# A change to a kernel

A Trainium2 kernel in Tile for eight cores. Each change is traced through the code before it is run; then its result is given, and at the end why.

## The inputs

From the reference program:

~~~python
D_MODEL = 1024
BATCH = 1
SEQ = 128
DEPTH = 2
DEC_BATCH = 1
DEC_SEQ = 256
PAST_LEN = 128
GRID_W = 64
N_MIXERS = 2
N_ATTN_LAYERS = (DEPTH + 1) // 2
N_FOURIER_LAYERS = DEPTH // 2
N_HEADS = 8
HEAD_DIM = 64
V_DIM = 2 * HEAD_DIM
Q_WIDTH = N_HEADS * 2 * HEAD_DIM
K_WIDTH = N_HEADS * 2 * HEAD_DIM
V_WIDTH = N_HEADS * V_DIM
QKV_WIDTH = Q_WIDTH + K_WIDTH + V_WIDTH
ROPE_BASE = 10000.0
Q_BLOCK = 128
N_FOURIER_GROUPS = 8
FOURIER_GROUP_DIM = D_MODEL // N_FOURIER_GROUPS
N_EXPERT_GROUPS = 4
EXPERTS_PER_GROUP = 8
N_EXPERTS = N_EXPERT_GROUPS * EXPERTS_PER_GROUP
D_EXPERT = 256
TOP_K_IN_GROUP = 2
N_MOD = 6
LN_EPS = 1e-5
DEEPNORM_ALPHA = (2.0 * DEPTH) ** 0.25
DEEPNORM_BETA = (8.0 * DEPTH) ** -0.25
kernel_name = "hybrid_diffattn_fnet_hmoe_diffusion_step"
_drawn_inputs = setup_float32
def setup_float32(seed: int = 0) -> dict:
    key = jax.random.key(0)
    ks = jax.random.split(key, 24)
    f32 = jnp.float32
    d = D_MODEL
    def nrm(k, shape, scale):
        return jax.random.normal(k, shape, f32) * scale
    return {
        "x_prompt": nrm(ks[0], (BATCH, SEQ, d), 1.0),
        "x_sample": nrm(ks[1], (DEC_BATCH, DEC_SEQ, d), 1.0),
        "cache_k": nrm(ks[2], (DEC_BATCH, N_ATTN_LAYERS, PAST_LEN, N_HEADS, 2 * HEAD_DIM), 1.0),
        "cache_v": nrm(ks[3], (DEC_BATCH, N_ATTN_LAYERS, PAST_LEN, N_HEADS, V_DIM), 1.0),
        "c": nrm(ks[4], (DEC_BATCH, d), 1.0),
        "c_ctx": nrm(ks[5], (d,), 1.0),
        "w_ada": nrm(ks[6], (DEPTH, d, N_MOD * d), d ** -0.5),
        "b_ada": nrm(ks[7], (DEPTH, N_MOD * d), 0.02),
        "ln_gain": 1.0 + nrm(ks[8], (DEPTH, 2, d), 0.02),
        "ln_bias": nrm(ks[9], (DEPTH, 2, d), 0.02),
        "w_qkv": nrm(ks[10], (N_ATTN_LAYERS, d, QKV_WIDTH), d ** -0.5),
        "w_attn_out": nrm(ks[11], (N_ATTN_LAYERS, V_WIDTH, d), V_WIDTH ** -0.5 * DEEPNORM_BETA),
        "lambda_q1": nrm(ks[12], (N_ATTN_LAYERS, HEAD_DIM), 0.1),
        "lambda_k1": nrm(ks[13], (N_ATTN_LAYERS, HEAD_DIM), 0.1),
        "lambda_q2": nrm(ks[14], (N_ATTN_LAYERS, HEAD_DIM), 0.1),
        "lambda_k2": nrm(ks[15], (N_ATTN_LAYERS, HEAD_DIM), 0.1),
        "subln_gain": 1.0 + nrm(ks[16], (N_ATTN_LAYERS, V_DIM), 0.02),
        "w_fourier_out": nrm(ks[17], (N_FOURIER_LAYERS, d, d), d ** -0.5 * DEEPNORM_BETA),
        "w_router_group": nrm(ks[18], (DEPTH, d, N_EXPERT_GROUPS), d ** -0.5),
        "w_router_expert": nrm(ks[19], (DEPTH, d, N_EXPERTS), d ** -0.5),
        "w_expert_gate": nrm(ks[20], (DEPTH, N_EXPERTS, d, D_EXPERT), d ** -0.5),
        "w_expert_up": nrm(ks[21], (DEPTH, N_EXPERTS, d, D_EXPERT), d ** -0.5),
        "w_expert_down": nrm(ks[22], (DEPTH, N_EXPERTS, D_EXPERT, d), D_EXPERT ** -0.5 * DEEPNORM_BETA),
    }
def setup_float32(seed=0):
    import zlib
    import numpy as np
    out = dict(_drawn_inputs(seed))
    spreads = {}
    factors = {'lambda_q1': 3.578, 'lambda_q2': 8.0, 'lambda_k2': 3.019, 'subln_gain': 5.857}
    for name, (base, spread) in spreads.items():
        noise = np.random.default_rng([zlib.crc32(name.encode()), seed]).standard_normal(out[name].shape)
        drawn = base * np.exp(spread * noise) if base else spread * noise
        out[name] = __import__('jax').numpy.asarray(drawn.astype(out[name].dtype))
    for name, factor in factors.items():
        out[name] = (out[name] * factor).astype(out[name].dtype)
    return out
def setup_inputs():
    return {k: jnp.asarray(v).astype(jnp.bfloat16) for k, v in setup_float32(0).items()}
~~~

## The kernel

This version passes the check below. Parts that the changes do not touch are left out, as marked.

~~~python
import math
import numpy as np
import ml_dtypes
import concourse.bass as bass
import concourse.tile as tile
from concourse import mybir
F32 = mybir.dt.float32
BF = mybir.dt.bfloat16
ALU = mybir.AluOpType
ACT = mybir.ActivationFunctionType
AX = mybir.AxisListType
G8 = [list(range(8))]
# ... lines 13 to 15 left out
LAM_INIT = 0.8 - 0.6 * math.exp(0.0)
# ... lines 17 to 19 left out
        "w_expert_gate": (None, R8, None, None),
        "w_expert_up": (None, R8, None, None),
        "w_expert_down": (None, R8, None, None),
    }
def _consts():
    b = ml_dtypes.bfloat16
    c = {}
    c["ident"] = np.eye(128).astype(b)
    rot = np.zeros((128, 128))
    cosT = np.zeros((128, 256))
    sinT = np.zeros((128, 256))
    inv = 10000.0 ** (-np.arange(16) / 16.0)
    t = np.arange(256)
    for p in range(128):
        w = p % 64
        axis, r = w // 32, w % 32
        f = r % 16
        pos = (t // 64) if axis == 0 else (t % 64)
        cosT[p] = np.cos(pos * inv[f])
        sinT[p] = np.sin(pos * inv[f])
        if r < 16:
            rot[p, p + 16] = -1.0
        else:
            rot[p, p - 16] = 1.0
    c["rotT"] = rot.T.astype(b)
    c["cs"] = np.concatenate([cosT, sinT], 1).astype(np.float32)
    i = np.arange(128)
    ang = 2 * np.pi * ((i[:, None] * i[None, :]) % 128) / 128
    c["cd"] = np.concatenate([np.cos(ang), -np.sin(ang)], 1).astype(b)
    def seq(S, n):
        k = np.arange(S)
        a = 2 * np.pi * ((k[:, None] * k[None, :]) % S) / S
        sc = 1.0 / math.sqrt(S * 128.0)
        C = (np.cos(a) * sc).reshape(S, 8, 1, n)
        Sn = (np.sin(a) * sc).reshape(S, 8, 1, n)
        return np.concatenate([C, Sn], 2).reshape(S, 8 * 2 * n).astype(b)
    c["seqP"] = seq(128, 16)
    c["seqS"] = seq(256, 32).reshape(8, 2, 16, -1).transpose(0, 2, 1, 3).reshape(256, -1).copy()
    sel = np.zeros((4, 4, 128))
    for j in range(4):
        sel[j, j, :] = 1.0
    c["sel"] = sel.reshape(4, 512).astype(b)
    return c
class Stream:
    pass
def kernel(tc, ins, outs):
    nc = tc.nc
    cst = {k: nc.inline_tensor(v, name="kc_" + k) for k, v in _consts().items()}
    E = mybir.EngineType
# ... lines 69 to 109 stand in the diff
        kw = {} if bufs is None else {"bufs": bufs}
        return W.tile(shape, dt, name=name, tag=tag or name, **kw)
    def ps(tag, shape, dt=F32):
        cnt[0] += 1
        return PS.tile(shape, dt, name=f"ps{cnt[0]}", tag="ps" + tag, bufs=PSB[tag])
    def ld(shape, dt, src, name, tag=None):
        t = sb(shape, dt, name, tag)
        SY.dma_start(out=t[:], in_=src)
        return t
    streams = []
    for name, n, T_, cond in (("P", 16, 128, 0), ("S", 32, 256, 1)):
        s = Stream()
        s.name, s.n, s.T, s.cond, s.nt = name, n, T_, cond, T_ // 128
        streams.append(s)
    SP_, SS = streams
    A.preload_act_table_set("natural_log_exp_and_others")
    paced = []
    def after(d, other):
        tc.add_manual_dep(d.ins, other.ins.name, mybir.DependencyInfo(mybir.DependencyClass.Sync, mybir.DependencyReason.DATA), reason="pace")
    def pdma(out, src):
        d = SY.dma_start(out=out, in_=src)
        if len(paced) >= PACE:
            after(d, paced[-PACE])
        paced.append(d)
        return d
    crow = sb([16, 128], BF, "crow")
    SY.dma_start(out=crow[0:8, :], in_=ins["c_ctx"][:].rearrange("(k p) -> k p", p=128))
# ... lines 137 to 143 stand in the diff
        l, m0, m1 = GRP[ix]
        w = (m1 - m0) * 128
        t = sb([128, 8, w], BF, f"wada{ix}", tag=("wada0", "wada", "wf")[ix])
        kn = 8 if w == 256 else 4
        for k0 in range(0, 8, kn):
            pdma(t[:, k0:k0 + kn, :],
                 ins["w_ada"][l, k0 * 128:(k0 + kn) * 128, bass.ds(pid * w + m0 * 1024, w)].rearrange("(k p) c -> p k c", p=128))
        wada[ix] = t
    ld_ada(0)
# ... lines 153 to 158 stand in the diff
    ld_qkv(0)
    epst = sb([128, 1], F32, "epst")
    V.memset(epst[:], EPS)
    ones = sb([128, 128], BF, "ones")
    V.memset(ones[:], 1.0 / 1024)
    one1 = sb([1, 128], BF, "one1")
    V.memset(one1[:], 1.0)
    def rsqrt(out, v, scale=1.0):
        A.activation(out, v, ACT.Ln, bias=epst[0:v.shape[0], :], scale=scale)
        A.activation(out, out, ACT.Exp, scale=-0.5)
    def gather(out_ap, in_ap, pat, stream, kind="repeat", sizes=None):
        phys = out_ap.to_physical() if isinstance(out_ap, bass.MultiPartitionAP) else out_ap
        with tc.collective(replica_groups=G8, shared_outs=[phys], sems=1, stream=stream) as cc:
# ... lines 172 to 177 stand in the diff
    V.tensor_scalar(sg[:], sg[:], 1.0, None, ALU.add)
    V.reciprocal(sg[:], sg[:])
    V.tensor_tensor(sg[:], crow[:], sg[:], ALU.mult)
    V.tensor_copy(sch[:, 0, :], sg[:])
    V.tensor_tensor(sch[:, 1, :], sg[:], sch[:, 0, :], ALU.subtract)
    pt = ps("S", [128, 2, 16], BF)
    for a in range(2):
        T.transpose(pt[:, a, :], sch[:, a, :], ident[0:16, 0:16])
    scT = sb([128, 2, 2, 8], BF, "scT")
    V.tensor_copy(scT[:].rearrange("p a c k -> p (a c k)"), pt[:].rearrange("p a c -> p (a c)"))
    bT = sb([128, 2, 6, 8], F32, "bT")
    mod = {}
    def ada_mm(ix, tag):
        l, m0, m1 = GRP[ix]
        nl = m1 - m0
        pm = ps(tag, [128, nl, 2, 2])
        for i in range(nl):
            for k in range(8):
                T.matmul(pm[:, i, :, :], lhsT=wada[ix][:, k, i * 128:(i + 1) * 128], rhs=scT[:, :, :, k], start=(k == 0), stop=(k == 7))
        mine = sb([128, nl, 2], F32, f"adam{ix}")
        part = sb([128, nl, 2], F32, f"adap{ix}")
# ... lines 199 to 205 stand in the diff
        l, m0, m1 = GRP[ix]
        nl = m1 - m0
        allm = mod[("all", ix)]
        d = sb([128, 2, nl, 8], F32, f"mod{ix}")
        V.tensor_tensor(
            d[:].rearrange("p c m k -> p c (m k)"), allm[:].rearrange("p r i c -> p c (r i)"),
            bT[:, l, m0:m1, :].rearrange("p m k -> p (m k)").unsqueeze(1).to_broadcast([128, 2, nl * 8]), ALU.add)
        for m in range(m0, m1):
            if m in (1, 4):
                V.tensor_scalar(d[:, :, m - m0, :], d[:, :, m - m0, :], 1.0, None, ALU.add)
            mod[(l, m)] = d[:, :, m - m0, :]
    for s in streams:
        s.xnT = sb([128, 8, s.T], BF, "xnT" + s.name, tag="fH" + s.name)
        s.hT = sb([128, 8, s.T], BF, "hT" + s.name, tag="act" + s.name)
        s.xn = []
    def lnx_stats(s, t):
        st = sb([128, 2, 6], F32, f"bst{s.name}{t}")
        for h in range(2):
            V.bn_stats(st[:, h, :], s.x[:, t, h * 512:(h + 1) * 512])
        mv = sb([128, 2], F32, f"bmv{s.name}{t}")
        V.bn_aggr(mv[:], st[:])
        rs = sb([128, 2], F32, f"brs{s.name}{t}")
        rsqrt(rs[:, 0:1], mv[:, 1:2])
        V.scalar_tensor_tensor(rs[:, 1:2], mv[:, 0:1], -1.0, rs[:, 0:1], ALU.mult, ALU.mult)
        return rs
    def lnx_apply(s, t, rs, tag):
# ... lines 232 to 245 stand in the diff
    cs = ld([128, 2, 256], F32, cst["cs"][:, :].rearrange("p (a t) -> p a t", a=2), "cs")
    rotT = ld([128, 128], BF, cst["rotT"][:, :], "rotT")
# ... lines 248 to 256 stand in the diff
    SY.dma_start(out=rows1[64:65, :], in_=ins["subln_gain"][:, :])
    for s, nm in ((SP_, "x_prompt"), (SS, "x_sample")):
        s.xo = sb([s.n, 1024], BF, "xo" + s.name, tag="fhr" + s.name)
        SY.dma_start(out=s.xo[:], in_=ins[nm][0, bass.ds(pid * s.n, s.n), :])
    ld_ada(1)
    wo = sb([128, 8, 1024], BF, "wo")
    for h0 in range(0, 8, 2):
        pdma(wo[:, h0:h0 + 2, :], ins["w_attn_out"][0, h0 * 128:(h0 + 2) * 128, :].rearrange("(h p) d -> p h d", p=128))
    sel = ld([4, 4, 128], BF, cst["sel"][:, :].rearrange("k (j m) -> k j m", j=4), "sel")
    wrb = sb([128, 2, 8, 36], BF, "wrb")
    for l in range(2):
        SY.dma_start(out=wrb[:, l, :, 0:4], in_=ins["w_router_group"][l, :, :].rearrange("(k p) c -> p k c", p=128))
        SY.dma_start(out=wrb[:, l, :, 4:36], in_=ins["w_router_expert"][l, :, :].rearrange("(k p) c -> p k c", p=128))
    wr = sb([128, 2, 8, 36], F32, "wr")
    wg, wu, wd = [], [], []
    def ld_exp(l):
        wg.append(sb([128, 4, 8, 256], BF, f"wg{l}"))
        wu.append(sb([128, 4, 8, 256], BF, f"wu{l}", tag="wo" if l else "wu0"))
        wd.append(sb([128, 4, 2, 1024], BF, f"wd{l}", tag="wada" if l else None))
        for e in range(4):
            pdma(wg[l][:, e, :, :], ins["w_expert_gate"][l, e, :, :].rearrange("(k p) f -> p k f", p=128))
            pdma(wu[l][:, e, :, :], ins["w_expert_up"][l, e, :, :].rearrange("(k p) f -> p k f", p=128))
        if l == 0:
            ld_ada(2)
# ... lines 281 to 298 stand in the diff
    def bias(l, i):
        o = 32 + (l * 2 + i) * 8
        return gb[:, o:o + 8]
    def modul_x(s):
        for k in range(8):
            sc, sh = mod[(0, 1)][:, s.cond, k:k + 1], mod[(0, 0)][:, s.cond, k:k + 1]
            if k % 4 < 2:
                V.tensor_scalar(s.hT[:, k, :], s.xnT[:, k, :], sc, sh, ALU.mult, ALU.add)
            elif k % 4 == 2:
                P_.tensor_scalar(s.hT[:, k, :], s.xnT[:, k, :], sc, sh, ALU.mult, ALU.add)
            else:
                A.activation(s.hT[:, k, :], s.xnT[:, k, :], ACT.Identity, bias=sh, scale=sc)
    def small():
        lp = sb([1, 2, 64], F32, "lp")
        V.tensor_tensor(lp[:], lam4[:, 0::2, :], lam4[:, 1::2, :], ALU.mult)
        ls = sb([1, 2], F32, "ls")
        V.tensor_reduce(ls[:], lp[:], AX.X, ALU.add)
        le = sb([1, 2], F32, "le")
        A.activation(le[:], ls[:], ACT.Exp)
        lneg = sb([1, 1], F32, "lneg")
        V.scalar_tensor_tensor(lneg[:], le[:, 1:2], -LAM_INIT, le[:, 0:1], ALU.add, ALU.subtract)
        lsp = sb([1, 2], BF, "lsp")
        V.tensor_copy(lsp[:, 0:1], lneg[:])
        V.tensor_tensor(lsp[:, 1:2], lneg[:], lsp[:, 0:1], ALU.subtract)
# ... lines 323 to 328 stand in the diff
        V.tensor_scalar(subg[:], gb[:, 64:65], 1.0 - LAM_INIT, None, ALU.mult)
    def own(s, tag):
        pt = ps(tag, [128, 8, s.n], BF)
        for k in range(8):
            T.transpose(pt[:, k, :], s.xo[:, k * 128:(k + 1) * 128], ident[0:s.n, 0:s.n])
        s.res = sb([128, 8, s.n], F32, "res" + s.name)
        A.copy(s.res[:], pt[:])
    def attn_tile(s, t, tag, on_t):
        nk = s.nk
        mx = sb([128, 2], F32, f"mx{s.name}{t}")
        sm = sb([128, 2], F32, f"sm{s.name}{t}")
        ex = sb([128, 2, nk], BF, f"ex{s.name}{t}", tag=("zb", "t")[t] + s.name)
        pp = []
        for j in range(2):
# ... lines 343 to 353 stand in the diff
        p0 = sb([128, nk], F32, f"p0{s.name}{t}", tag=("z", "h")[t] + s.name)
# ... lines 355 to 380 stand in the diff
        nk = s.nk = s.T if s is SP_ else s.T + 128
# ... lines 382 to 399 stand in the diff
            A.copy(s.kT[:, T_:], pt[:])
            raw = sb([128, 2, T_], BF, "rawqk")
            A.activation(raw[:, 0, :], pq[0][:], ACT.Copy, scale=0.125)
            V.tensor_copy(raw[:, 1, :], pq[1][:])
            t12 = sb([128, 2, 2, T_], F32, "rp", tag="wada0")
            t1, t2 = t12[:, 0, :, :], t12[:, 1, :, :]
            V.scalar_tensor_tensor(t1[:, 0, :], pq[0][:], 0.125, cs[:, 0, :], ALU.mult, ALU.mult)
            V.tensor_tensor(t1[:, 1, :], pq[1][:], cs[:, 0, :], ALU.mult)
            pr = ps(tg, [128, 2, T_])
            T.matmul(pr[:], lhsT=rotT[:], rhs=raw[:], start=True, stop=True)
# ... lines 410 to 416 stand in the diff
            p = ps("M", [128, 3 - lo, 128])
            for m in range(lo, 3):
                for k in range(8):
                    T.matmul(p[:, m - lo, :], lhsT=s.hT[:, k, t * 128:(t + 1) * 128], rhs=wqk_v[m][:, k, :], start=(k == 0), stop=(k == 7))
            if s is SP_:
                V.tensor_copy(s.v[:, 0, :], p[:, 1, :])
# ... lines 423 to 447 stand in the diff
            pdma(t[:, h0:h0 + 2, :], ins["w_fourier_out"][0, h0 * 128:(h0 + 2) * 128, :].rearrange("(h p) d -> p h d", p=128))
        cd = ld([128, 2, 128], BF, cst["cd"][:, :].rearrange("p (a t) -> p a t", a=2), "cd")
        SP_.seq = sb([128, 1, 32], BF, "seqP")
        SY.dma_start(out=SP_.seq[:, 0, :], in_=cst["seqP"][:, bass.ds(pid * 32, 32)])
        SS.seq = sb([128, 2, 64], BF, "seqS")
        SY.dma_start(out=SS.seq[:], in_=cst["seqS"][:, bass.ds(pid * 64, 64)].rearrange("(p t) c -> p t c", p=128))
        return t, cd
    def send_kv():
        kvall = sb([128, 2, 8, 128], BF, "kvall", tag="fHS")
        for i in range(2):
            gather(kvall[:, i, :, :], kvout[:, i, :], "R p f -> S p R f", "m")
        for i in range(2):
            SY.dma_start(out=outs[2 + i][0, 0, :, :, :], in_=kvall[:, i, :, :])
    def bn(ap, s):
        return ap.unsqueeze(2).to_broadcast([128, 8, s.n])
    def bk(ap, s, m=8):
        return ap.unsqueeze(1).to_broadcast([128, m, s.n])
    def norm(s, z, gn, bs, tagx, outs_):
        n = s.n
# ... lines 467 to 504 stand in the diff
        if yout is None:
            y = sb([128, 8, s.n], F32, "y" + s.name + tagx, tag="y" + s.name)
            s.res = y
            yout = y[:]
        yield from norm(s, z, gain(l, i), bias(l, i), tagx + "a", [(V, yout)])
    def modulate(s, l, i, tagx, outs_):
        sh, sc = mod[(l, 0 if i == 0 else 3)][:, s.cond, :], mod[(l, 1 if i == 0 else 4)][:, s.cond, :]
        yield from norm(s, s.res, sc, sh, tagx + "b", outs_)
    def proj(s, w, act, out):
        p = ps(s.name, [128, 8, s.n])
        for k in range(8):
# ... lines 516 to 522 stand in the diff
        tg = f"{s.name}{l}"
        hh = sb([128, 8, n], BF, "hh" + s.name)
        h = sb([128, 8, n], F32, "h" + tg, tag="h" + s.name)
        yield from modulate(s, l, 1, f"{l}1", [(V, hh[:]), (V, h[:])])
        s.hall = sb([128, 8, 8, n], BF, "hall" + s.name)
        gather(s.hall[:], hh[:], "R p k f -> S p R k f", s.name)
# ... lines 529 to 542 stand in the diff
        lef = lem[:].rearrange("p g e -> p (g e)")
# ... lines 544 to 567 stand in the diff
        cwb = sb([128, 4, T_], BF, "cwb" + tg)
        act = sb([128, 8, T_], BF, "act" + tg)
        mm = T_ / 256 * 1.05
        held = []
        def mul_cw(j, f, p1):
            V.tensor_tensor(act[:, j * 2 + f, :], p1[:], cwb[:, j, :], ALU.mult)
        for j in range(4):
            for f in range(2):
                p = ps("M", [128, 2, T_])
# ... lines 577 to 583 stand in the diff
                A.activation(th[:], th[:], ACT.Ln, bias=1.0)
                A.activation(th[:], th[:], ACT.Exp, scale=-1.0)
                V.tensor_tensor(p1[:], p[:, 0, :], th[:], ALU.mult)
                V.tensor_tensor(p1[:], p1[:], p[:, 1, :], ALU.mult)
                held.append((j, f, p1))
                if (j, f) == (1, 0):
                    for jj in range(4):
                        pc = ps(s.name, [128, T_])
                        T.matmul(pc[:], lhsT=sel[:, jj, :], rhs=s.cwa[:], start=True, stop=True)
                        (A.copy if jj % 2 else V.tensor_copy)(cwb[:, jj, :], pc[:])
                if (j, f) >= (1, 0):
                    for h_ in held:
                        mul_cw(*h_)
                    held.clear()
        for half in range(2):
            yT = sb([128, 8, 4, n], BF, f"yT{half}" + tg)
            for k in range(4):
                p = ps("M", [128, 8, n])
                for jf in range(8):
                    T.matmul(p[:], lhsT=wd[l][:, jf // 2, jf % 2, (half * 4 + k) * 128:(half * 4 + k + 1) * 128], rhs=act[:, jf, :], start=(jf == 0), stop=(jf == 7))
                if k % 2:
# ... lines 605 to 611 stand in the diff
                pz = ps(s.name, [128, 4, n])
# ... lines 613 to 620 stand in the diff
            for k in range(4):
                T.transpose(p[:, k, :], src[:, half * 4 + k, :], ident[:])
            o = dst[:, half * 512:(half + 1) * 512]
            if half:
                A.copy(o, p[:].rearrange("n k d -> n (k d)"))
            else:
                V.tensor_copy(o, p[:].rearrange("n k d -> n (k d)"))
    def fourier(s, out):
        n = s.n
        tg = s.name
        hb = sb([128, 8, n], BF, "fhb" + tg, tag="hh" + tg)
# ... lines 632 to 644 stand in the diff
            p = ps(s.name, [128, half, 2 * n])
            for k in range(half):
                for t in range(s.nt):
                    T.matmul(p[:, k, :], lhsT=H[:, t, (k0 + k) * 128:(k0 + k + 1) * 128], rhs=s.seq[:, t, :], start=(t == 0), stop=(t == s.nt - 1))
            if k0:
# ... lines 650 to 664 stand in the diff
        r = []
# ... lines 666 to 672 stand in the diff
        r = []
# ... lines 674 to 687 stand in the diff
            SY.dma_start(out=o[0, :, :], in_=fin[:, 0, :])
        else:
            gather(fin[:], yrow[:], "R (f t) d -> S (R t) f d", s.name, sizes={"f": 2})
            ov = o[0, :, :].rearrange("(r f t) d -> f r t d", f=2, t=16)
            for f in range(2):
                SY.dma_start(out=ov[f], in_=fin[:, f, :])
    def stream_P():
        yield from attention(SP_)
        yield from rest(SP_, outs[0])
    def stream_S():
        yield from attention(SS)
# ... lines 699 to 717 stand in the diff
~~~

## The check

Each version is built for the chip and then run in the instruction-level simulator with its race detector on. The run must end, and the outputs must be finite and agree with the reference within bounds. A version can fail by a data race, a semaphore race, a deadlock, NaN or inf, wrong values, a read of memory that it has not written, or a refusal by the build. The simulator fills memory that was never written with NaN and refuses most reads of bytes that still belong to an earlier tile. Tile gives a tile its slot at its first write; tiles of one tag take their slots in the order in which the code first writes them, while other ready work may be reordered; a deadlock over slots is found when the kernel is built.

## Change 1, to the kernel above

~~~diff
--- before.py
+++ after.py
@@ -69,41 +69,88 @@
     with tc.sbuf_pool(name="wp", bufs=1) as W, tc.psum_pool(name="pp", bufs=1) as PS:
         with tc.manual_schedule(engines={E.PE, E.Activation, E.DVE, E.Pool}):
             build(tc, nc, ins, outs, cst, W, PS)
-def merge(gens):
-    pe = 0.0
-    state = []
-    for t0, g in gens:
-        state.append([t0, g, 0.0])
-    def prime(s):
+class Clock:
+    def __init__(self):
+        self.eng = {}
+        self.rdy = {}
+        self.end = 0.0
+    @staticmethod
+    def aps(a, kw):
+        return [x for x in list(a) + list(kw.values()) if hasattr(x, "tensor") and hasattr(x, "shape")]
+    def op(self, eng, cost, outs_, ins_, lat=0.13):
+        start = self.eng.get(eng, 0.0)
+        for x in ins_:
+            start = max(start, self.rdy.get(x.tensor.name, 0.0) + lat)
+        end = start + cost
+        self.eng[eng] = end
+        for x in outs_:
+            self.rdy[x.tensor.name] = max(self.rdy.get(x.tensor.name, 0.0), end)
+        self.end = end
+        return end
+    def when(self, t):
+        return self.rdy.get(t[:].tensor.name, 0.0)
+def free(ap):
+    n = 1
+    for d in ap.shape[1:]:
+        n *= int(d)
+    return n
+class Eng:
+    def __init__(self, real, name, clk):
+        self.real, self.name, self.clk = real, name, clk
+    def __getattr__(self, op):
+        f = getattr(self.real, op)
+        def call(*a, **kw):
+            res = f(*a, **kw)
+            ap = Clock.aps(a, kw)
+            if ap:
+                o = ap[0]
+                n = free(o)
+                ins_ = ap[1:]
+                if self.name == "PE":
+                    n = free(kw["rhs"]) if "rhs" in kw else free(a[1])
+                    c = max(0.027, n * 0.00045)
+                    if "rhs" in kw and kw["rhs"].dtype == F32:
+                        c *= 4
+                elif self.name == "DVE":
+                    n = max(n, free(ins_[0])) if ins_ else n
+                    fast = op in ("tensor_copy", "tensor_scalar") and o.dtype == BF
+                    c = 0.07 + n * (0.00055 if fast else 0.00104)
+                elif self.name == "ACT":
+                    n = max(n, free(ins_[0])) if ins_ else n
+                    c = 0.09 + n * 0.0009
+                else:
+                    c = 0.1 + n * 0.002
+                outs_ = [o] + ([kw["accum_out"]] if "accum_out" in kw else [])
+                self.clk.op(self.name, c, outs_, ins_)
+            return res
+        return call
+def when_next(clk, r):
+    if r == "pe":
+        return clk.eng.get("PE", 0.0)
+    return clk.end if r is None else r
+def merge(clk, gens):
+    state = [[t, g] for t, g in gens]
+    while state:
+        s = min(state, key=lambda q: q[0])
+        yield s[0]
         try:
-            r = next(s[1])
+            s[0] = when_next(clk, next(s[1]))
         except StopIteration:
             state.remove(s)
-            return
-        if isinstance(r, tuple):
-            s[2] = r[1]
-        else:
-            s[0] += r
-            s[2] = 0.0
-    for s in list(state):
-        prime(s)
-    while state:
-        s = min(state, key=lambda q: max(q[0], pe) if q[2] else q[0])
-        if s[2]:
-            pe = max(s[0], pe) + s[2]
-            s[0] = pe
-        prime(s)
-def both(*gens):
-    gens = list(gens)
-    while gens:
-        for g in list(gens):
-            try:
-                r = next(g)
-                yield (r if isinstance(r, tuple) else r / len(gens))
-            except StopIteration:
-                gens.remove(g)
 def build(tc, nc, ins, outs, cst, W, PS):
-    V, A, P_, T, SY = nc.vector, nc.scalar, nc.gpsimd, nc.tensor, nc.sync
+    clk = Clock()
+    V, A, P_, T = (Eng(e, n, clk) for e, n in ((nc.vector, "DVE"), (nc.scalar, "ACT"), (nc.gpsimd, "POOL"), (nc.tensor, "PE")))
+    class SYq:
+        @staticmethod
+        def dma_start(out, in_):
+            d = nc.sync.dma_start(out=out, in_=in_)
+            if hasattr(out, "tensor") and out.tensor.name not in dram:
+                n = int(out.shape[0]) * free(out) * (4 if out.dtype == F32 else 2)
+                q = clk.eng["DMA"] = max(clk.eng.get("DMA", 0.0), 1.0) + n / 330e3 * (2 if int(out.shape[-1]) < 256 else 1)
+                clk.rdy[out.tensor.name] = q + 1.6
+            return d
+    dram = {o.tensor.name if hasattr(o, "tensor") else o.name for o in outs}
+    SY = SYq
     PSB = {"P": 2, "S": 3, "M": 3}
     cnt = [0]
     def sb(shape, dt, name, tag=None, bufs=None):
@@ -137,7 +184,7 @@
     SY.dma_start(out=crow[8:16, :], in_=ins["c"][0, :].rearrange("(k p) -> k p", p=128))
     ident = ld([128, 128], BF, cst["ident"][:, :], "ident")
     SP_.x = ld([128, 1, 1024], BF, ins["x_prompt"][0, :, :].rearrange("(t p) d -> p t d", p=128), "xP", "hallP")
-    pid = SY.partition_id()
+    pid = nc.sync.partition_id()
     GRP = [(0, 0, 2), (0, 2, 6), (1, 0, 6)]
     wada = [None] * 3
     def ld_ada(ix):
@@ -153,6 +200,9 @@
     SS.x = ld([128, 2, 1024], BF, ins["x_sample"][0, :, :].rearrange("(t p) d -> p t d", p=128), "xS", "hallS")
     rows2 = sb([96, 128], BF, "rows2")
     SY.dma_start(out=rows2[:], in_=ins["b_ada"][:, :].rearrange("l (m p) -> (l m) p", p=128))
+    lam4 = sb([1, 4, 64], BF, "lam4")
+    for i, nm in enumerate(("lambda_q1", "lambda_k1", "lambda_q2", "lambda_k2")):
+        SY.dma_start(out=lam4[:, i, :], in_=ins[nm][:, :])
     wqk_v = [sb([128, 8, 128], BF, f"wqkv{m}", tag=("cwbS", "yT0S", "yT1S")[m]) for m in range(3)]
     def ld_qkv(m):
         return SY.dma_start(out=wqk_v[m][:], in_=ins["w_qkv"][0, :, bass.ds(pid * 128 + m * 1024, 128)].rearrange("(k p) c -> p k c", p=128))
@@ -172,6 +222,11 @@
             (recv,) = cc.sems
             inc = cc.remote_dma_broadcast_einops(out_ap, in_ap, remote_sem=recv, sizes=sizes, **{kind: pat})
             cc.wait_inc(recv, inc, acquire=[phys])
+        src, dst = in_ap.tensor.name, out_ap.tensor.name
+        n = int(out_ap.shape[0]) * free(out_ap) * (4 if in_ap.dtype == F32 else 2)
+        q = clk.eng["DMA"] = max(clk.eng.get("DMA", 0.0), clk.rdy.get(src, 0.0) + 0.7) + n / 330e3 + 0.05
+        clk.rdy[dst] = max(clk.rdy.get(dst, 0.0), q + 1.9)
+        return clk.rdy[dst]
     sg = sb([16, 128], F32, "sg")
     A.activation(sg[:], crow[:], ACT.Exp, scale=-1.0)
     sch = sb([16, 2, 128], BF, "sch")
@@ -199,7 +254,7 @@
         V.tensor_copy(part[:], pm[:, :, 0, :])
         s_last = V.tensor_tensor(mine[:], part[:], pm[:, :, 1, :], ALU.add)
         allm = sb([128, 8, nl, 2], F32, f"adaa{ix}")
-        gather(allm[:], mine[:], "R p a c -> S p R a c", "m")
+        mod[("t", ix)] = gather(allm[:], mine[:], "R p a c -> S p R a c", "m")
         mod[("all", ix)] = allm
         return s_last
     def ada_fin(ix):
@@ -232,14 +287,18 @@
         xn = sb([128, 1024], BF, f"xn{s.name}{t}", tag="fhrS" if s is SP_ else f"yr{t}S")
         pt = ps(tag, [128, 8, 128], BF)
         for h in range(2):
-            A.activation(xn[:, h * 512:(h + 1) * 512], s.x[:, t, h * 512:(h + 1) * 512], ACT.Identity, bias=rs[:, 1:2], scale=rs[:, 0:1])
+            if h:
+                A.activation(xn[:, h * 512:(h + 1) * 512], s.x[:, t, h * 512:(h + 1) * 512], ACT.Identity, bias=rs[:, 1:2], scale=rs[:, 0:1])
+            else:
+                V.tensor_scalar(xn[:, 0:512], s.x[:, t, 0:512], rs[:, 0:1], rs[:, 1:2], ALU.mult, ALU.add)
             for k in range(h * 4, h * 4 + 4):
                 T.transpose(pt[:, k, :], xn[:, k * 128:(k + 1) * 128], ident[:])
-        o = s.xnT[:, :, t * 128:(t + 1) * 128]
-        V.tensor_copy(o[:, 0:4, :], pt[:, 0:4, :])
-        A.copy(o[:, 4:8, :], pt[:, 4:8, :])
-    rsP = lnx_stats(SP_, 0)
-    lnx_apply(SP_, 0, rsP, "P")
+        def fin():
+            o = s.xnT[:, :, t * 128:(t + 1) * 128]
+            V.tensor_copy(o[:, 0:4, :], pt[:, 0:4, :])
+            A.copy(o[:, 4:8, :], pt[:, 4:8, :])
+        return fin
+    rs0 = lnx_stats(SP_, 0)
     gate = ada_mm(0, "M")
     for m in (1, 2):
         after(ld_qkv(m), gate)
@@ -248,9 +307,6 @@
     ckv = sb([128, 2, 128], BF, "ckv")
     SY.dma_start(out=ckv[:, 0, :], in_=ins["cache_k"][0, 0, :, bass.ds(pid, 1), :].rearrange("t h d -> t (h d)"))
     SY.dma_start(out=ckv[:, 1, :], in_=ins["cache_v"][0, 0, :, bass.ds(pid, 1), :].rearrange("t h d -> t (h d)"))
-    lam4 = sb([1, 4, 64], BF, "lam4")
-    for i, nm in enumerate(("lambda_q1", "lambda_k1", "lambda_q2", "lambda_k2")):
-        SY.dma_start(out=lam4[:, i, :], in_=ins[nm][:, :])
     rows1 = sb([72, 128], BF, "rows1")
     SY.dma_start(out=rows1[0:32, :], in_=ins["ln_gain"][:, :, :].rearrange("l i (k p) -> (l i k) p", p=128))
     SY.dma_start(out=rows1[32:64, :], in_=ins["ln_bias"][:, :, :].rearrange("l i (k p) -> (l i k) p", p=128))
@@ -281,18 +337,22 @@
         for e in range(4):
             pdma(wd[l][:, e, :, :], ins["w_expert_down"][l, e, :, :].rearrange("(k p) f -> p k f", p=128))
     ld_exp(0)
-    rsS = [lnx_stats(SS, 0)]
-    lnx_apply(SS, 0, rsS[0], "S")
-    rsS.append(lnx_stats(SS, 1))
-    lnx_apply(SS, 1, rsS[1], "S")
-    pt = ps("P", [128, 96], BF)
-    T.transpose(pt[:], rows2[:], ident[0:96, 0:96])
-    V.tensor_copy(bT[:], pt[:].rearrange("p (l m k) -> p l m k", l=2, m=6))
-    ada_fin(0)
     kvout = sb([128, 2, 128], BF, "kvout")
     nlam = sb([128, 1], F32, "nlam")
     gb = sb([128, 65], F32, "gb")
     subg = sb([128, 1], F32, "subg")
+    f0 = lnx_apply(SP_, 0, rs0, "P")
+    rs1 = lnx_stats(SS, 0)
+    f0()
+    f1 = lnx_apply(SS, 0, rs1, "S")
+    rs2 = lnx_stats(SS, 1)
+    f1()
+    pt = ps("P", [128, 96], BF)
+    T.transpose(pt[:], rows2[:], ident[0:96, 0:96])
+    V.tensor_copy(bT[:], pt[:].rearrange("p (l m k) -> p l m k", l=2, m=6))
+    f2 = lnx_apply(SS, 1, rs2, "S")
+    f2()
+    ada_fin(0)
     def gain(l, i):
         o = (l * 2 + i) * 8
         return gb[:, o:o + 8]
@@ -323,6 +383,7 @@
         pl = ps("M", [128, 2])
         T.matmul(pl[:], lhsT=one1[:], rhs=lsp[:], start=True, stop=True)
         V.tensor_reduce(nlam[:], pl[:], AX.X, ALU.add)
+        yield clk.when(rows1)
         pt = ps("M", [128, 65], BF)
         T.transpose(pt[:], rows1[0:65, :], ident[0:65, 0:65])
         V.tensor_copy(gb[:], pt[:])
@@ -343,11 +404,11 @@
             p = ps(tag, [128, nk])
             T.matmul(p[:], lhsT=s.qT[j * 64:(j + 1) * 64, t * 128:(t + 1) * 128], rhs=s.kT[j * 64:(j + 1) * 64, :], start=True, stop=True)
             pp.append(p)
-        yield 0.3
+        yield
         for j in range(2):
             V.tensor_reduce(mx[:, j:j + 1], pp[j][:], AX.X, ALU.max, negate=True)
             A.activation(ex[:, j, :], pp[j][:], ACT.Exp, bias=mx[:, j:j + 1], accum_out=sm[:, j:j + 1])
-            yield 0.7
+            yield
         rc = sb([128, 2], F32, f"rc{s.name}{t}")
         V.reciprocal(rc[:], sm[:])
         V.tensor_tensor(rc[:, 1:2], rc[:, 1:2], nlam[:], ALU.mult)
@@ -355,26 +416,26 @@
         A.activation(p0[:], ex[:, 0, :], ACT.Copy, scale=rc[:, 0:1])
         pd = sb([128, nk], BF, f"pd{s.name}{t}", tag=("y" + s.name, None)[t])
         V.scalar_tensor_tensor(pd[:], ex[:, 1, :], rc[:, 1:2], p0[:], ALU.mult, ALU.add)
-        yield 1.3
+        yield
         ptp = ps(tag, [128, nk // 128, 128], BF)
         for b in range(nk // 128):
             T.transpose(ptp[:, b, :], pd[:, b * 128:(b + 1) * 128], ident[:])
         pdT = sb([128, nk // 128, 128], BF, f"pdT{s.name}{t}")
         V.tensor_copy(pdT[:], ptp[:])
-        yield 0.8
+        yield
         po = ps(tag, [128, 128])
         for b in range(nk // 128):
             T.matmul(po[:], lhsT=pdT[:, b, :], rhs=s.vs[b], start=(b == 0), stop=(b == nk // 128 - 1))
         sq = sb([128, 128], F32, f"sq{s.name}{t}")
         ss = sb([128, 1], F32, f"ss{s.name}{t}")
         A.activation(sq[:], po[:], ACT.Square, accum_out=ss[:])
-        yield 0.7
+        yield
         rs = sb([128, 1], F32, f"ors{s.name}{t}")
         rsqrt(rs[:], ss[:], 1.0 / 128)
         on = sb([128, 128], BF, f"on{s.name}{t}")
         V.tensor_scalar(on[:], po[:], rs[:], None, ALU.mult)
         on_t[t] = on
-        yield 0.9
+        yield
     def attention(s):
         T_ = s.T
         tg = s.name
@@ -382,18 +443,17 @@
         s.kT = sb([128, nk], BF, "kT" + s.name)
         s.qT = sb([128, T_], BF, "qT" + s.name)
         modul_x(s)
-        yield 1.5
+        yield
         pq = []
         for m in range(2):
             p = ps(tg, [128, T_])
             for k in range(8):
                 T.matmul(p[:], lhsT=wqk_v[m][:, k, :], rhs=s.hT[:, k, :], start=(k == 0), stop=(k == 7))
             pq.append(p)
-            yield 0.5
+            yield
         if s is SP_:
             A.activation(s.qT[:], pq[0][:], ACT.Copy, scale=0.125)
             V.tensor_copy(s.kT[:, 0:T_], pq[1][:])
-            small()
         else:
             pt = ps("M", [128, 128], BF)
             T.transpose(pt[:], ckv[:, 0, :], ident[:])
@@ -410,7 +470,7 @@
             V.tensor_tensor(t2, pr[:], cs[:, 1, :].unsqueeze(1).to_broadcast([128, 2, T_]), ALU.mult)
             V.tensor_tensor(s.kT[:, 0:T_], t1[:, 1, :], t2[:, 1, :], ALU.add)
             V.tensor_tensor(s.qT[:], t1[:, 0, :], t2[:, 0, :], ALU.add)
-        yield 0.4
+        yield
         s.v = sb([128, nk // 128, 128], BF, "v" + s.name)
         for t in range(s.nt):
             lo = 1 if s is SP_ else 2
@@ -423,25 +483,26 @@
                 A.copy(kvout[:], p[:])
             else:
                 A.copy(s.v[:, t, :], p[:, 0, :])
-            yield 0.1
+            yield
         s.vs = [s.v[:, t, :] for t in range(s.nt)]
         if s is SS:
             s.vs.append(ckv[:, 1, :])
-            yield 1.5
+            yield
         oT = sb([128, 8, s.n], BF, "oT" + s.name)
         on_t = {}
         if s is SP_:
             yield from attn_tile(s, 0, "P", on_t)
         else:
-            yield from both(attn_tile(s, 0, "S", on_t), attn_tile(s, 1, "M", on_t))
+            yield from merge(clk, [(clk.end, attn_tile(s, 0, "S", on_t)), (clk.end, attn_tile(s, 1, "M", on_t))])
         po_t = ps(tg, [128, s.nt, 128], BF)
         for t in range(s.nt):
             T.transpose(po_t[:, t, :], on_t[t][:], ident[:])
         A.activation(oT[:].rearrange("p s n -> p (s n)"), po_t[:].rearrange("p t q -> p (t q)"), ACT.Copy, scale=subg[:])
         s.oall = sb([128, 8, s.n], BF, "oall" + s.name)
         gather(s.oall[:], oT[:], "R p S f -> S p R f", s.name, kind="rearrange")
+        yield
         own(s, tg)
-        yield 2.8
+        yield clk.when(s.oall)
     def later_loads():
         t = sb([128, 8, 1024], BF, "wf")
         for h0 in range(0, 8, 2):
@@ -467,38 +528,39 @@
         zb = sb([128, 8, 2, n], BF, "zb" + s.name + tagx, tag="zb" + s.name)
         V.tensor_copy(zb[:, :, 0, :], z[:])
         A.activation(zb[:, :, 1, :], z[:], ACT.Square)
-        yield 0.5
+        yield
         p = ps(s.name, [128, 2, n])
         for k in range(8):
             T.matmul(p[:], lhsT=ones[:], rhs=zb[:, k, :, :], start=(k == 0), stop=(k == 7))
-        yield 0.4
+        yield
         st = sb([128, 2, n], F32, "st" + s.name + tagx, tag="st" + s.name, bufs=2)
         t = sb([128, 8, n], F32, "t" + s.name + tagx, tag="t" + s.name)
         A.activation(st[:, 0, :], p[:, 0, :], ACT.Square)
-        yield 0.25
+        yield
         V.tensor_tensor(st[:, 0, :], p[:, 1, :], st[:, 0, :], ALU.subtract)
-        yield 0.25
+        yield
         rsqrt(st[:, 1, :], st[:, 0, :])
         V.tensor_tensor(t[:], z[:], bk(p[:, 0, :], s), ALU.subtract)
         V.tensor_tensor(t[:], t[:], bn(gn, s), ALU.mult)
-        yield 0.7
+        yield
         V.tensor_tensor(t[:], t[:], bk(st[:, 1, :], s), ALU.mult)
-        yield 0.3
+        yield
         for eng, o in outs_:
             eng.tensor_tensor(o, t[:], bn(bs, s), ALU.add)
-        yield 0.4
+        yield
     def zpart(s, l, i, z, pout, k0, k1):
         g = mod[(l, 2 if i == 0 else 5)][:, s.cond, k0:k1]
         V.tensor_tensor(z[:, k0:k1, :], pout, g.unsqueeze(2).to_broadcast([128, k1 - k0, s.n]), ALU.mult)
-        yield 0.3
+        yield
         V.scalar_tensor_tensor(z[:, k0:k1, :], s.res[:, k0:k1, :], ALPHA, z[:, k0:k1, :], ALU.mult, ALU.add)
-        yield 0.3
+        yield
     def postnorm(s, l, i, pout, tagx, yout=None):
         z = sb([128, 8, s.n], F32, "z" + s.name + tagx, tag="z" + s.name)
         if isinstance(pout, list):
             for h in range(2):
-                pz = pout[h]()
-                yield 0.5
+                yield pout[h][1]
+                pz = pout[h][0]()
+                yield
                 yield from zpart(s, l, i, z, pz[:], h * 4, h * 4 + 4)
         else:
             yield from zpart(s, l, i, z, pout, 0, 8)
@@ -516,7 +578,7 @@
             for h in range(8):
                 T.matmul(p[:, k, :], lhsT=w[:, h, k * 128:(k + 1) * 128], rhs=act[:, h, :], start=(h == 0), stop=(h == 7))
             if k % 2:
-                yield ("pe", 0.45)
+                yield "pe"
         out.append(p)
     def moe_front(s, l):
         n = s.n
@@ -529,14 +591,14 @@
         p = ps(s.name, [n, 36])
         for k in range(8):
             T.matmul(p[:], lhsT=h[:, k, :], rhs=wr[:, l, k, :], start=(k == 0), stop=(k == 7))
-        yield 0.9
+        yield
         sm = sb([n, 16], F32, "rsm" + tg)
         V.tensor_reduce(sm[:, 0:1], p[:, 0:4], AX.X, ALU.max)
         pen = sb([n, 4], F32, "pen" + tg)
         V.tensor_scalar(pen[:], p[:, 0:4], sm[:, 0:1], -1e30, ALU.is_lt, ALU.mult)
         lem = sb([n, 4, 8], F32, "lem" + tg)
         V.tensor_tensor(lem[:], p[:, 4:36].rearrange("p (g e) -> p g e", g=4), pen[:].unsqueeze(2).to_broadcast([n, 4, 8]), ALU.add)
-        yield 0.6
+        yield
         V.tensor_scalar(sm[:, 1:2], sm[:, 0:1], -1.0, None, ALU.mult)
         ge = sb([n, 4], F32, "ge" + tg)
         A.activation(ge[:], p[:, 0:4], ACT.Exp, bias=sm[:, 1:2], accum_out=sm[:, 2:3])
@@ -544,24 +606,24 @@
         m8 = sb([n, 8], F32, "m8" + tg)
         V.max(m8[:], lef)
         V.tensor_scalar(sm[:, 3:4], m8[:, 0:1], -1.0, None, ALU.mult)
-        yield 0.5
+        yield
         A.activation(sm[:, 4:5], m8[:, 1:2], ACT.Exp, bias=sm[:, 3:4])
         ee = sb([n, 32], F32, "ee" + tg)
         A.activation(ee[:], lef, ACT.Exp, bias=sm[:, 3:4])
         V.scalar_tensor_tensor(sm[:, 5:6], sm[:, 4:5], 1.0, sm[:, 2:3], ALU.add, ALU.mult)
         V.reciprocal(sm[:, 6:7], sm[:, 5:6])
-        yield 0.6
+        yield
         V.tensor_scalar(ee[:], ee[:], sm[:, 6:7], None, ALU.mult)
         cw = sb([n, 32], BF, "cw" + tg)
         V.scalar_tensor_tensor(cw[:], lef, m8[:, 1:2], ee[:], ALU.is_ge, ALU.mult)
-        yield 0.4
+        yield
         pt = ps(s.name, [32, n], BF)
         T.transpose(pt[:], cw[:], ident[0:n, 0:n])
         cwT = sb([32, n], BF, "cwT" + tg)
         V.tensor_copy(cwT[:], pt[:])
         s.cwa = sb([4, 8, n], BF, "cwa" + s.name)
         gather(s.cwa[:], cwT[:], "R (S e) t -> S e R t", s.name + "c", kind="rearrange")
-        yield 0.5
+        yield
     def moe_experts(s, l, out):
         n, T_ = s.n, s.T
         tg = s.name
@@ -577,7 +639,7 @@
                 for a, w in ((0, wg[l]), (1, wu[l])):
                     for k in range(8):
                         T.matmul(p[:, a, :], lhsT=w[:, j, k, f * 128:(f + 1) * 128], rhs=s.hall[:, :, k, :], start=(k == 0), stop=(k == 7))
-                    yield ("pe", mm)
+                    yield "pe"
                 th = sb([128, T_], F32, "moth", tag="moth" + tg, bufs=2)
                 p1 = sb([128, T_], F32, "mop1", tag="mop1" + tg, bufs=4)
                 A.activation(th[:], p[:, 0, :], ACT.Exp, scale=-1.0)
@@ -605,7 +667,7 @@
                     A.copy(yT[:, :, k, :], p[:])
                 else:
                     V.tensor_copy(yT[:, :, k, :], p[:])
-                yield ("pe", mm)
+                yield "pe"
             yr = sb([128, 8, 4, n], BF, f"yr{half}" + tg)
             gather(yr[:], yT[:], "R p S k f -> S p R k f", s.name + "ab"[half], kind="rearrange")
             def pz_(yr=yr):
@@ -613,8 +675,7 @@
                 for r in range(8):
                     T.matmul(pz[:], lhsT=ident[:], rhs=yr[:, r, :, :], start=(r == 0), stop=(r == 7))
                 return pz
-            out.append(pz_)
-        yield 2.5 if n == 16 else 3.0
+            out.append((pz_, clk.when(yr)))
     def to_rows(s, src, dst, n):
         for half in range(2):
             p = ps(s.name, [n, 4, 128], BF)
@@ -632,13 +693,13 @@
         yield from modulate(s, 1, 0, "10", [(V, hb[:])])
         hr = sb([n, 1024], BF, "fhr" + tg)
         to_rows(s, hb, hr, n)
-        yield 1.0
+        yield
         H = sb([128, s.nt, 1024], BF, "fH" + tg)
         if s.nt == 1:
             gather(H[:, 0, :], hr[:], "R t d -> S (R t) d", s.name)
         else:
             gather(H[:], hr[:], "R (f t) d -> S (R t) f d", s.name, sizes={"f": 2})
-        yield 3.0 if n == 16 else 3.8
+        yield clk.when(H)
         pq = sb([128, 8, 2 * n], BF, "fpq" + tg)
         half = 8 if n == 16 else 4
         for k0 in range(0, 8, half):
@@ -650,15 +711,15 @@
                 A.copy(pq[:, k0:k0 + half, :], p[:])
             else:
                 V.tensor_copy(pq[:, k0:k0 + half, :], p[:])
-            yield 0.5
-        yield 0.4
+            yield
+        yield
         p = ps(s.name, [128, 8, n])
         for k in range(8):
             for a in range(2):
                 T.matmul(p[:, k, :], lhsT=cd[:, a, :], rhs=pq[:, k, a * n:(a + 1) * n], start=(a == 0), stop=(a == 1))
         f = sb([128, 8, n], BF, "ff" + tg)
         V.tensor_copy(f[:], p[:])
-        yield 0.9
+        yield
         yield from proj(s, wf, f, out)
     def rest(s, o):
         n = s.n
@@ -666,7 +727,7 @@
         yield from proj(s, wo, s.oall, r)
         yield from postnorm(s, 0, 0, r[0][:], "00")
         yield from moe_front(s, 0)
-        yield 2.2
+        yield clk.when(s.hall)
         r = []
         yield from moe_experts(s, 0, r)
         yield from postnorm(s, 0, 1, r, "01")
@@ -674,14 +735,14 @@
         yield from fourier(s, r)
         yield from postnorm(s, 1, 0, r[0][:], "10")
         yield from moe_front(s, 1)
-        yield 2.2
+        yield clk.when(s.hall)
         r = []
         yield from moe_experts(s, 1, r)
         yb = sb([128, 8, n], BF, "yb" + s.name)
         yield from postnorm(s, 1, 1, r, "11", yout=yb[:])
         yrow = sb([n, 1024], BF, "yrow" + s.name, tag="fhr" + s.name)
         to_rows(s, yb, yrow, n)
-        yield 1.0
+        yield
         fin = sb([128, s.nt, 1024], BF, "fin" + s.name, tag="fH" + s.name)
         if s.nt == 1:
             gather(fin[:, 0, :], yrow[:], "R t d -> S (R t) d", s.name)
@@ -699,19 +760,20 @@
         yield from rest(SS, outs[1])
     def side():
         nonlocal wf, cd
-        P_.tensor_copy(wr[:], wrb[:])
+        yield from small()
+        yield clk.when(wada[1])
         ada_mm(1, "M")
-        yield 3.0
+        yield mod[("t", 1)]
         ada_fin(1)
-        yield 12.0
+        yield clk.when(wrb)
+        V.tensor_copy(wr[:], wrb[:])
+        yield clk.when(wada[2])
         ada_mm(2, "M")
-        yield 4.0
+        yield mod[("t", 2)]
         ada_fin(2)
         wf, cd = later_loads()
-        yield 2.0
+        ld_exp(1)
         send_kv()
-        yield 1.0
-        ld_exp(1)
-        yield 0.1
     wf = cd = None
-    merge([(0.0, stream_P()), (1.0, stream_S()), (6.0, side())])
+    for _ in merge(clk, [(clk.end, stream_P()), (clk.end, stream_S()), (clk.end, side())]):
+        pass
~~~

### Trace

1. Hunks in diff order.
 - `merge`/`both` are replaced by `Clock`, `Eng` and a new `merge`. These are build-time bookkeeping that choose the emission order.
 - `build` wraps V, A, P_, T in `Eng` and `SY` in `SYq`.
 - `pid` now comes from `nc.sync`.
 - The `lam4` loads move ahead of `wqk_v`.
 - `gather` returns an estimated time, kept in `mod[("t", ix)]`.
 - `lnx_apply` moves half of the xn write to DVE and returns `fin` (PSUM to `xnT`).
 - `lnx_apply(SP_, ...)` and the S ones move below `ld_exp(0)`. Tags involved: `fhrS`, `yr0S`, `yr1S`, `fHP`, `fHS`.
 - `small()` leaves `attention(SP_)` for `side()`, with a yield before `gb`.
 - Yields change to clock values.
 - `own` sits after an extra yield.
 - `pout` entries become (function, time) tuples.
 - `side` is reordered: the `wr` copy goes to DVE, and `ld_exp(1)` comes before `send_kv`.

2. Wrapper. `Eng.__getattr__` forwards `f(*a, **kw)` unchanged and returns its result, so `after(d, gate)` still receives an instruction. `A.preload_act_table_set` has no access-pattern argument, so `if ap:` skips the bookkeeping. Operands are not altered here.

3. New DVE operand in `lnx_apply`. `V.tensor_scalar(xn[:, 0:512], s.x[:, t, 0:512], rs[:, 0:1], rs[:, 1:2], ALU.mult, ALU.add)` computes x*rstd + (-mean*rstd), which equals the Identity activation with scale and bias. Both scalars are [128,1] F32 and share a dtype, as the Trainium skill's VectorE page requires of two pointer scalars. All operands start at partition 0. Legal.

4. Names read early. `fin` closes over `pt`, `s` and `t` of its own call. `f0()` precedes `modul_x(SP_)`, and `f1()` and `f2()` precede `modul_x(SS)`. Is `lam4` written before `small`? Its DMAs now stand earlier, so yes.

5. `small()` in `side`. Ties in `min` go to the first entry, so P emits `modul_x`, then S does, then `side` runs `small` up to `yield clk.when(rows1)`. That part writes `nlam` long before `attn_tile` reads it. The second part writes `gb` and `subg`. The DMA bytes up to `rows1`, with narrow loads doubled, come to about 3.4 MB, so about 13 us on the clock. P needs the projections, two softmax halves, the transposes, `po` and the rsqrt before the `scale=subg[:]` read. From a start near 15 us that is past 16 us. The order looks sound by estimate, with a modest margin.

6. Does `ada_fin(1)` run before `mod[(0, 2)]` is looked up in `zpart`? The preloads amount to about 14.5 MB, so `clk.eng["DMA"]` stands near 45 us. The `oall` gathers and the ada gather, all emitted around 17 to 25 us, land within about half a microsecond of one another, near 47. After `oall`, P still emits four `"pe"` chunks of 16 matmuls at 0.027 us, about 1.7 us, before `zpart`. `side` becomes the minimum inside that window, so the lookup finds its key. `wr` is copied next, before `moe_front`. Closed by estimate.

7. PSUM tags across yields. "M" has 3 slots. Attention tile 1 holds two in `pp`, and every other "M" user at that time (`small`, `ada_mm`, the v projection) emits its reads before it yields. In the experts each stream holds one. In the preamble, `f1` holds one "S" tile across `lnx_stats` and then evacuates it. "P" holds `f0`'s tile until `f0()`. No PSUM cycle follows.

8. `ld_exp(1)` before `send_kv`. `wu1` takes tag `wo`, whose readers are the two `proj(s, wo, ...)` calls. `wd1` takes tag `wada`, read by `ada_mm(1)`. Neither set of readers needs `kvall`. No cycle here.

9. SBUF tags touched by moving `lnx_apply`. The pool is `tc.sbuf_pool(name="wp", bufs=1)`, and `sb` passes no `bufs` unless one is given, so each of these tags has one slot. The moved line is
 `xn = sb([128, 1024], BF, f"xn{s.name}{t}", tag="fhrS" if s is SP_ else f"yr{t}S")`.
 For P this is `xnP0` in tag `fhrS`. Who else uses `fhrS`? `s.xo = sb([s.n, 1024], BF, "xo" + s.name, tag="fhr" + s.name)` gives `xoS` in tag `fhrS`, first written by `SY.dma_start(out=s.xo[:], ...)` just before `ld_ada(1)`. `hr` and `yrow` of S come much later.

10. Order of first writes in `fhrS`.
 - Before the change: `lnx_apply(SP_, 0, rsP, "P")` stood above `gate = ada_mm(0, "M")`, so `xnP0` was written first. Its transposes were emitted at once, and the `xoS` load came afterwards: `xnP0`, then `xoS`.
 - After the change: no hunk moves the `xo` loop, while `f0 = lnx_apply(SP_, 0, rs0, "P")` stands after `ld_exp(0)`. The order is now `xoS`, then `xnP0`.
 Slots are given at first write, in code order, so `xoS` takes the single slot and `xnP0` must wait until `xoS` is released.

11. When is `xoS` released? After its last reader. Its printed readers are the transposes in `own`: `T.transpose(pt[:, k, :], s.xo[:, k * 128:(k + 1) * 128], ident[0:s.n, 0:s.n])`. `own(SS)` is emitted at the end of `attention(SS)`, after the `oall` gather and a yield.

12. Could those transposes run early, since they need only `xoS` and `ident`? `tc.manual_schedule(engines={E.PE, E.Activation, E.DVE, E.Pool})` covers PE, so PE keeps code order. On PE, the `xnP0` transposes in `lnx_apply` come first, then all of attention, then `own(SS)`. The chain is:
 - DVE `V.tensor_scalar(xn[:, 0:512], ...)` waits for the release of `xoS`.
 - That release waits for PE's `own(SS)` transposes.
 - Those stand behind PE's `T.transpose(pt[:, k, :], xn[...], ident[:])` of `xnP0`.
 - These wait for the DVE write of `xn`.
 The cycle closes. DVE is also held in order, so `modul_x` and everything after it are stuck too.

13. Could the `xoS` DMA be deferred behind `xnP0`, SP not being in the manual set? Tiles of one tag are first written in the order of the code, so SP's freedom does not swap these two. Is `xoP` affected? Its tag is `fhrP`, which `xnP0` does not use.

14. The same question for the S tiles. `xnS0` and `xnS1` use `yr0S` and `yr1S`; the other users are the `yr` tiles of the S experts, emitted far later, so the order is kept. `xnT` in `fHS` is still written before `kvall` and `H`. `hall` tags hold `x`, read by the stats and `lnx_apply` before `hall` is written. Only `fhrS` is inverted.

15. Weighing. The estimate-dependent orders in steps 5 and 6 come out sound. The inversion in `fhrS` does not depend on any timing estimate: both first writes sit in straight-line code before `merge` runs, the tag has one slot, and the readers of `xoS` follow the blocked writer's consumers on an ordered PE. The forecast is a deadlock over a tile slot, found when the kernel is built.

Verdict before the run: it deadlocks (chance of passing: 4 in 100).

### Result

The version deadlocked.

~~~text
concourse.bass_interp.DeadlockException: Deadlock detected!
Tile xnP0_242 (needed by I-249, InstActivation from kernel.py::103) is waiting for a slot of tag 'fhrS' of pool 'wp' (bufs=1); all of that tag's slots are held by xoS_202.
Tile wf_833 (needed by I-834, InstDMACopy from kernel.py::146) is waiting for a slot of tag 'wf' (without tag= or offset=, a tile's tag is its name) of pool 'wp' (bufs=1); all of that tag's slots are held by wada2_231.
If the tiles on a line above must be live at the same time, raise bufs= for their tag or give some of them another tag.
Core 0, ins I-245, InstMatmult from kernel.py::103 deadlocked waiting for instruction I-244, InstTensorScalarPtr from kernel.py::103 to complete in instruction I-245
Core 0, ins I-246, InstMatmult from kernel.py::103 deadlocked waiting for instruction I-244, InstTensorScalarPtr from kernel.py::103 to complete in instruction I-246
Core 0, ins I-248, InstMatmult from kernel.py::103 deadlocked waiting for instruction I-247, InstMatmult from /
~~~

## Trying a fix

Steps 10 to 12 found this fault: xnP0_242 waits for the one slot of fhrS, held by xoS_202, and I-245 and I-246 wait for I-244. The wf_833 line follows, since stuck PE never reaches ada_mm(2), the reader of wada2_231. xnP0 needs a tag whose next first write comes later.

~~~diff
--- before.py
+++ after.py
@@ -285,5 +285,5 @@
         return rs
     def lnx_apply(s, t, rs, tag):
-        xn = sb([128, 1024], BF, f"xn{s.name}{t}", tag="fhrS" if s is SP_ else f"yr{t}S")
+        xn = sb([128, 1024], BF, f"xn{s.name}{t}", tag="yr1S" if s is SP_ else f"yr{t}S")
         pt = ps(tag, [128, 8, 128], BF)
         for h in range(2):
~~~

Tag yr1S now gets xnP0, then xnS1, then the S expert tiles. The transposes that release xnP0 are emitted before xnS1 is written, so no cycle forms, and fhrS starts with xoS. All these tiles take 2048 bytes per partition, so no space is added; emission order should not move. Left is a second fault hidden by the first, such as in ld_exp(1) before send_kv or a left-out user of yr1S. Chance of passing: 80 in 100.

The patched version passed the check.

The run confirms the cure: with `xnP0` in `yr1S` the build reports no deadlock over a slot, and the `wf` line went with the first. It also shows no second fault behind it in the simulator; the patched version was not run on a chip. No order is added: DVE writes `xnS1` after `f1()`, whose copies already follow the `xnP0` transposes on PE. Nothing of the change is given up, and no other printed tag needs mending.

## Why change 1 failed

The deciding rule is the slot rule given with the check: a tile takes its slot at its first write, and tiles of one tag are first written in the code's order. In the kernel before the change, `lnx_apply(SP_, 0, rsP, "P")` stood above `gate = ada_mm(0, "M")`, so `xnP0` was written and transposed before the `xoS` load. That order protected the shared tag.

On a chip. The build stops while the instructions are being ordered, so no program exists and nothing reaches a chip.

The trace in hindsight. Steps 10 to 12 decided it, on printed lines. Step 1 is false in "and the S ones move below `ld_exp(0)`": in the version before the change both `lnx_apply(SS, ...)` calls already stood below `ld_exp(0)`; only the P call crossed it. The finding does not use this. Step 8 did not look at the `wf`/`wada2` wait that the message also prints.

The emission order of steps 5 and 6 rests on clock estimates. The patched version changes only one tag, and its run bears out the outcome of those steps and the `ld_exp(1)` order of step 8. It does not measure the margins estimated there.

To carry over. When a change moves the first write of a tile past the first write of another tile with the same single-slot tag, compare the new order with the old, and check whether the new holder's last reader stands behind the waiter's first write or its consumers on an engine kept in code order.
